# A change to a kernel

A Trainium2 kernel in raw Bass. Each change is traced through the code before it is run; then its result is given, and at the end why.

## The inputs

From the reference program:

~~~python
D_MODEL = 1024
BATCH = 1
SEQ = 512
DEPTH = 2
DEC_BATCH = 8
DEC_SEQ = 8
PAST_LEN = 4096
PAGE_SIZE = 128
N_MIXERS = 2
N_LAYERS_A = (DEPTH + 1) // 2
N_LAYERS_B = DEPTH // 2
PLE_DIM = 256
CONV_W = 4
D_RNN = 1536
N_BLOCKS_A = 6
BLOCK_A = D_RNN // N_BLOCKS_A
LRU_C = 8.0
INNER_M = 2 * D_MODEL
N_HEADS_M = 4
HEAD_DIM_M = INNER_M // N_HEADS_M
QKV_BLOCK = 4
N_QKV_BLOCKS = INNER_M // QKV_BLOCK
CHUNK_M = 64
D_FF = ((8 * D_MODEL + 3 * 256 - 1) // (3 * 256)) * 256
EPS = 1e-6
kernel_name = "hybrid_rglru_mlstm_decoder_step"
~~~

The reference program's inputs, by name, type and shape:

~~~text
x_prompt: float32 [1, 512, 1024]
x_sample: float32 [8, 8, 1024]
state_rglru_conv: float32 [1, 8, 3, 1536]
state_rglru_h: float32 [1, 8, 1536]
state_mlstm_conv: float32 [1, 8, 3, 2048]
state_mlstm_C: float32 [1, 8, 4, 512, 512]
state_mlstm_n: float32 [1, 8, 4, 512]
state_mlstm_m: float32 [1, 8, 4]
p_prompt: float32 [2, 1, 512, 256]
p_sample: float32 [2, 8, 8, 256]
norm_mix: float32 [2, 1024]
norm_ffn: float32 [2, 1024]
norm_final: float32 [1024]
rg_w_in: float32 [1, 1024, 3072]
rg_conv_w: float32 [1, 4, 1536]
rg_conv_b: float32 [1, 1536]
rg_w_r: float32 [1, 6, 256, 256]
rg_b_r: float32 [1, 1536]
rg_w_i: float32 [1, 6, 256, 256]
rg_b_i: float32 [1, 1536]
rg_lambda: float32 [1, 1536]
rg_w_out: float32 [1, 1536, 1024]
ml_w_in: float32 [1, 1024, 4096]
ml_conv_w: float32 [1, 4, 2048]
ml_conv_b: float32 [1, 2048]
ml_w_q: float32 [1, 512, 4, 4]
ml_w_k: float32 [1, 512, 4, 4]
ml_w_v: float32 [1, 512, 4, 4]
ml_w_gates: float32 [1, 6144, 8]
ml_b_gates: float32 [1, 8]
ml_norm: float32 [1, 2048]
ml_w_out: float32 [1, 2048, 1024]
ffn_w_up: float32 [2, 1024, 5632]
ffn_w_down: float32 [2, 2816, 1024]
ple_w_proj: float32 [2, 256, 1024]
ple_w_gate: float32 [2, 1024, 1024]
ple_b_gate: float32 [2, 1024]
~~~

## The kernel

This version passes the check below. Parts that the changes do not touch are left out, as marked.

~~~python
import itertools
from contextlib import ExitStack, contextmanager
import concourse.bass as bass
from concourse import mybir
F32 = mybir.dt.float32
F32R = mybir.dt.float32r
ALU = mybir.AluOpType
ACT = mybir.ActivationFunctionType
ds = bass.ds
P = 128
D_MODEL, SEQ, DEC_B, DEC_S = 1024, 512, 8, 8
N_STOK = DEC_B * DEC_S
# ... lines 13 to 19 stand in the diff
CX, CR, CI, CF = D_MODEL // P, D_RNN // P, INNER // P, D_FF // P
GROUPS = [(0, 8), (8, 8), (16, 6)]
EPS = 1e-6
SEG = TAIL + DEC_S
XB0 = TAIL + SEQ
# ... lines 25 to 31 left out
FIRST = 1
UNITS = 8
CSLOTS = 6
# ... lines 35 to 54 left out
def head_order(h):
    if h == 0:
        order = [("v0", (4,)), ("v1", (5,)), ("v2", (6,)), ("v3", (7,)), ("v4", (0,)),
                 ("q0", (1,)), ("q1", (4,)), ("q2", (5,)), ("q3", (6,)), ("qs", (7,)), ("gates", (2, 3)), ("vs", (0, 1)), ("gate_rows", (2, 3)),
                 ("k0", (4,)), ("k1", (5,)), ("k2", (6,)), ("k3", (7,)), ("ks", (4,)), ("sc0", (2,)), ("sc13", (3,)), ("sc2s", (1,)),
                 ("cols", (0,)), ("sel0", (4,)), ("sel1", (5,)), ("sel2", (6,))]
    else:
        order = [("sel0", (4,)), ("sel1", (5,)), ("sel2", (6,)), ("v0", (7,)), ("v1", (0,)), ("v2", (2,)), ("v3", (3,)), ("v4", (4,)),
                 ("q0", (5,)), ("q1", (6,)), ("q2", (7,)), ("q3", (0,)), ("qs", (1,)), ("hs", (2, 3)), ("vs", (4, 5)),
                 ("k0", (6,)), ("k1", (7,)), ("k2", (0,)), ("k3", (1,)), ("ks", (2,)), ("sc0", (3,)), ("sc13", (2,)), ("sc2s", (1,))]
    order += [("st", (0, 7)), ("r0", (4,)), ("r1", (5,)), ("r2", (6,)), ("r3", (7,)), ("u0", UNIT_BANKS), ("u1", UNIT_BANKS),
              ("pv0", (2,)), ("pv1", (3,)), ("u2", UNIT_BANKS), ("pv2", (1,)), ("pv3", (2,)),
              ("n0", (0,)), ("u3", UNIT_BANKS), ("den", (3,)), ("ds", (1,)), ("u4", UNIT_BANKS), ("cp0", (2,)),
              ("u5", UNIT_BANKS), ("cp1", (3,)), ("u6", UNIT_BANKS), ("cp2", (1,)), ("n1", (0,)), ("u7", UNIT_BANKS),
              ("cp3", (2,)), ("cn", (3,)), ("nt", (1,))]
    return [(h - 1 if name == "hs" else h, name, banks) for name, banks in order]
PIECES = [piece for h in range(HEADS) for piece in head_order(h)] + [(HEADS - 1, "hs", (4, 5, 6))]
BANKS = {(h, name): banks for h, name, banks in PIECES}
DONE = {(h, name): i + 1 for i, (h, name, _) in enumerate(PIECES)}
def at(h, name):
    return BANKS[h, name][0]
FREED = {(h, name, b): sum(b in banks for _, _, banks in PIECES[:i + 1])
         for i, (h, name, own) in enumerate(PIECES) for b in own}
# ... lines 78 to 81 left out
    def __init__(self, step=1):
        self.step, self.at, self.k, self.j, self.per = step, 0, 0, None, 0
# ... lines 84 to 97 left out
def loop(eng, n, per):
    with eng.Fori(0, n) as j:
        Tally.looped = per
        for t, p in per.items():
            t.j, t.per, t.k = j, p, 0
        yield j
        for t, p in per.items():
            assert t.k == p, (t.k, p)
            t.j, t.k, t.at = None, 0, t.at + p * n
        Tally.looped = None
def hybrid_trunk(nc, I, O):
    ctx = ExitStack()
    with ctx:
        def sb_in(stack, name, shape, dt=F32):
            return stack.enter_context(nc.sbuf_tensor(name, shape, dt))
# ... lines 113 to 126 left out
        X = sb("X", [P, CX, T])
        RSTD = sb("RSTD", [P, T])
        SQUARE_SUM = sb("SQUARE_SUM", [P, 2, T])
        SQUARES = sb("SQUARES", [P, 2, T])
        IDENT = sb("IDENT", [P, P])
        ONES = sb("ONES", [P, P])
        VECS1 = sb("VECS1", [P, P])
        VECS2 = sb("VECS2", [P, P])
        LAM8 = sb("LAM8", [P, 3, CR])
        EPS_COL = sb("EPS_COL", [P, 1])
# ... lines 137 to 151 left out
        M_OLD = sb("M_OLD", [HEADS, DEC_B])
        GATE_BIAS = sb("GATE_BIAS", [HEADS, 2])
        M_OUT = sb("M_OUT", [HEADS, 1 + DEC_B])
        KEY_COLS = sb("KEY_COLS", [P, len(TOKEN_TILES), 8])
# ... lines 156 to 162 stand in the diff
            W_LO = sb_in(pw, "W_LO", [P, 4, 2, 256], F32R)
        with ExitStack() as pc:
            C_HALVES = sb_in(pc, "C_HALVES", [P, CSLOTS, 2, HD])
        with ExitStack() as pr:
            KEY_W_STACK = sb_in(pr, "KEY_W_STACK", [HEADS, 2, P])
            rowt = lambda n: sb_in(pr, n, [HEADS, T])
            I_ROW, F_ROW, ABS_F, LOG_F, B_SUM, A_ROW, KEY_W_ROW, M_ROW, RUN_MASK, RUN_NEG = map(
                rowt, ("I_ROW", "F_ROW", "ABS_F", "LOG_F", "B_SUM", "A_ROW", "KEY_W_ROW", "M_ROW", "RUN_MASK", "RUN_NEG"))
# ... lines 171 to 179 stand in the diff
            Y_ROWS = sb_in(p1, "Y_ROWS", [P, 2, D_MODEL])
            RG_ROWS = sb_in(p1, "RG_ROWS", [36, D_RNN])
            ML_ROWS = sb_in(p1, "ML_ROWS", [27, INNER])
# ... lines 183 to 192 stand in the diff
            TANH_T = sb_in(p0, "TANH_T", [P, 2, T])
            A_PAD = sb_in(p0, "A_PAD", [P, 2, WSCAN])
            U_PAD = sb_in(p0, "U_PAD", [P, 2, WSCAN])
            H_PAD = sb_in(p0, "H_PAD", [P, 2, WSCAN])
# ... lines 197 to 203 left out
            RG_IN_ROWS = sb_in(pl, "RG_IN_ROWS", [32, D_RNN])
            ML_IN_ROWS = sb_in(pl, "ML_IN_ROWS", [24, INNER])
# ... lines 206 to 212 stand in the diff
        with ExitStack() as p2:
            above(p2, "weights2", 24)
# ... lines 215 to 246 left out
        ps = ctx.enter_context(nc.psum_tensor("ps", [P, 8, 512], F32))
        psv = ps[:, :, :].rearrange("p (s m h) n -> p s m h n", s=2, m=2)
# ... lines 249 to 253 left out
        psum_freed = [sem("psum0_freed"), sem("psum1_freed")]
# ... lines 255 to 258 left out
        act_step, dve_step, pool_step = sem("act_step"), sem("dve_step"), sem("pool_step")
        x_ready = sem("x_ready")
        xn_hi = sem("xn_hi")
        xn_ready = sem("xn_ready")
# ... lines 263 to 268 left out
        pads_ready, conv_done, xc_hi, xc_ready = sem("pads_ready"), sem("conv_done", FIRST), sem("xc_hi", FIRST), sem("xc_ready")
        tails_out, h_out = sem("tails_out", FIRST), sem("h_out", FIRST)
        gelu_done, s_ready, a_ready = sem("gelu_done"), sem("s_ready"), sem("a_ready")
        v_in, v_ready, scan_done = sem("v_in"), sem("v_ready"), sem("scan_done", FIRST)
        y_ready, y_hi, y_lo = sem("y_ready"), sem("y_hi"), sem("y_lo", FIRST)
# ... lines 274 to 281 left out
        piece_done = sem("piece_done")
        bank_freed = [sem(f"bank{i}_freed") for i in range(8)]
# ... lines 284 to 290 left out
        c_stored = [sem(f"c_stored{i}", 16 * FIRST) for i in range(CSLOTS)]
        fv_ready, sd_ready, h_done = sem("fv_ready"), sem("sd_ready"), sem("h_done")
# ... lines 293 to 305 stand in the diff
        def tight(t):
            return t[:, :, 0:SEQ], t[:, :, SEQ:T].rearrange("p m (b t) -> p m b t", b=DEC_B)
# ... lines 308 to 311 left out
        def _(sp):
# ... lines 313 to 326 left out
            def rg_slab(src, own, dve_own):
                if dve_own is None:
                    sp.wait_ge(lo_ready, own + RING)
# ... lines 330 to 341 left out
            def rg_block_slab(n, src):
                own, dve_own = freed_by(n - 4) if n >= 4 else (n - 3, None)
# ... lines 344 to 365 left out
            def ffn(layer):
                up, down = I["ffn_w_up"][layer], I["ffn_w_down"][layer]
                for g0, gn in GROUPS:
                    with loop(sp, gn // 2, {lo_t: 8}) as j:
                        for off in (0, D_FF):
                            for k in range(4):
                                slab(w_slab(up, k, ds(j * 256 + off + g0 * P, 256)))
                    ks = gn // 2
                    with loop(sp, 1 if ks % 2 else 2, {lo_t: ks * (4 if ks % 2 else 2)}) as j:
                        for m in range(4 if ks % 2 else 2):
                            for k in range(ks):
                                slab(w_slab(down, g0 // 2 + k, ds(j * 512 + m * 256, 256)))
            def ple(layer):
                for m in range(4):
                    slab(w_slab(I["ple_w_proj"][layer], 0, slice(m * 256, m * 256 + 256)))
                with loop(sp, 2, {lo_t: 8}) as j:
                    for m in range(2):
                        for k in range(4):
                            slab(w_slab(I["ple_w_gate"][layer], k, ds(j * 512 + m * 256, 256)))
# ... lines 385 to 468 left out
            for i, (t0, n) in enumerate(TOKEN_TILES):
                sp.wait_ge(out_rows, i + 1)
                dst = O["y_prompt"][0, t0:t0 + n, :] if t0 < SEQ else O["y_sample"].rearrange("b t d -> (b t) d")
# ... lines 472 to 480 left out
        def _(pool):
            slabs, step, conv_t, sq_t, misc = Tally(), Tally(), Tally(), Tally(), Tally()
            uses = [Tally(), Tally()]
            scans, ys = Tally(), Tally()
# ... lines 485 to 582 left out
            def ffn(gh=G_HI, gl=G_LO):
                for g, (g0, gn) in enumerate(GROUPS):
                    with loop(pool, gn // 2, {slabs: 8, ys: 1}) as j:
                        for k in range(8):
                            split_lo()
                        pool.wait_ge(y_hi, ys.adv())
                        g_lo(j, gh, gl, GATED)
                    ks = gn // 2
                    n = 4 if ks % 2 else 2
                    with loop(pool, 4 // n, {slabs: ks * n}) as j:
                        for k in range(ks * n):
                            split_lo()
            def ple(clear, last):
                for k in range(4):
                    split_lo()
                misc.adv()
                next_norm()
                pool.wait_ge(acc_clear, clear)
                for j in (range(2) if last else (None,)):
                    if last:
                        body(j)
                    else:
                        with loop(pool, 2, {slabs: 8, sq_t: 2}) as j:
                            body(j)
# ... lines 607 to 613 left out
            def link(ins):
                ins.then_inc(pool_step, 1)
                pool.wait_ge(pool_step, step.adv())
# ... lines 617 to 724 left out
        def _(act):
            slabs, step, sq_t, misc, jobs = Tally(), Tally(), Tally(), Tally(), Tally()
            raw_t = [Tally(16) for _ in range(4)]
            uses = [Tally(), Tally()]
            xr, blk, conv_t = Tally(), Tally(), Tally()
            phase = [0]
            def link(ins):
                ins.then_inc(act_step, 1)
                act.wait_ge(act_step, step.adv())
# ... lines 734 to 746 left out
            def prep(c0, gain, hi, norm=True):
# ... lines 748 to 756 left out
                if norm:
                    before = sq_t.adv() - 1
# ... lines 759 to 762 left out
            def std(s):
                uses[s].adv()
                act.wait_ge(misc_done, misc.adv() + FIRST)
                act.activation(RSTD[:, :].rearrange("p (h n) -> p h n", h=2), ps[:, 4 * s:4 * s + 2, 0:HALF_T], ACT.Sqrt,
                               bias=EPS_COL[:, :], scale=1.0 / D_MODEL).then_inc(psum_freed[s], 1)
# ... lines 768 to 806 left out
            def xc_split(s):
                act.wait_ge(conv_done, s + 1 + FIRST)
# ... lines 809 to 812 left out
                act.activation(XC_HI[:, :, SEQ:T].rearrange("p m (b t) -> p m b t", b=DEC_B),
                               x[:, :, XB0:XB0 + DEC_B * SEG].rearrange("p m (b t) -> p m b t", b=DEC_B)[:, :, :, 0:DEC_S],
                               ACT.Copy).then_inc(xc_hi, 1)
            def gelu(s):
                act.wait_ge(psum_freed[1], psum_base[1] + g_use(s))
                act.activation(GELU_T[:, :, :], GELU_T[:, :, :], ACT.Gelu_apprx_tanh).then_inc(gelu_done, 1)
# ... lines 819 to 833 stand in the diff
                for m in range(2):
                    c = 2 * b + m
                    ins = act.activation(TANH_T[:, m, :], R_GATE[:, m, :], ACT.Tanh, scale=LAM8[:, 0, c:c + 1])
# ... lines 837 to 849 left out
            def y_split(b):
                act.wait_ge(y_ready, b + 1)
                act.activation(Y_HI[:, 2 * b:2 * b + 2, :], Y_F32[:, :, :], ACT.Copy).then_inc(y_hi, 1)
# ... lines 853 to 900 left out
            def ffn(last_out, gh):
                for g, (g0, gn) in enumerate(GROUPS):
                    with loop(act, gn // 2, {**split_per(8), jobs: 8, uses[0]: 1, uses[1]: 1, blk: 1}) as j:
                        for k in range(4):
                            split_hi()
                        b = blk.adv()
                        act.wait_ge(psum_freed[0], uses[0].adv())
                        stand_alone(act)
                        act.activation(GATE[:, :, :], GATE[:, :, :], ACT.Silu).then_inc(silu_done, 1)
                        for k in range(4):
                            split_hi()
                        jobs.adv(8)
                        uses[1].adv()
                        act.wait_ge(y_ready, b)
                        stand_alone(act)
                        act.activation(gh[:, ds(2 * j, 2), :], GATED[:, :, :], ACT.Copy).then_inc(y_hi, 1)
                    ks = gn // 2
                    n = 4 if ks % 2 else 2
                    lastg = g == len(GROUPS) - 1
                    with loop(act, 4 // n, {**split_per(ks * n), jobs: ks * n, uses[0]: n // 2, uses[1]: n // 2,
                                            xr: n if lastg else 0}) as j:
                        for m in range(n):
                            for k in range(ks):
                                split_hi()
                            jobs.adv(ks)
                            uses[m % 2].adv()
                            if lastg:
                                prep(4 * j + 2 * m, None, last_out, norm=False)
            def ple(layer, P_HI, P_PROJ, gain, dst, acc0):
                act.wait_ge(misc_done, misc.adv() + FIRST)
                act.activation(P_HI[:, :, 0:SEQ], ps[:, 0:4:2, 0:SEQ], ACT.Copy)
                act.activation(P_HI[:, :, SEQ:T], ps[:, 1:4:2, 0:N_STOK], ACT.Copy).then_inc(pt_hi, 1)
                uses[0].adv()
                for m in range(4):
                    split_hi()
# ... lines 936 to 942 stand in the diff
                        for k in range(4):
                            split_hi()
                        act.wait_ge(slab_used, jobs.adv(4) + 2 * RING)
                        stand_alone(act)
                        s = (m + 1) % 2
                        uses[s].adv()
# ... lines 949 to 956 stand in the diff
                            act.wait_ge(acc_ready, sq_t.adv() - 1)
                            act.activation(SQUARES[:, :, :], X[:, ds(4 * j + 2 * m, 2), :], ACT.Square).then_inc(sq_ready, 1)
                        else:
                            prep(4 * j + 2 * m, gain, dst)
# ... lines 961 to 970 left out
            def ml_pads(n):
                if n:
                    act.wait_ge(conv_done, RG_N + n + FIRST)
                act.activation(XM_PAD[:, :, XB0:XB0 + DEC_B * SEG].rearrange("p m (b t) -> p m b t", b=DEC_B)[:, :, :, 0:TAIL],
                               ML_CONV_IN[:, 2 * n:2 * n + 2, :].rearrange("p m (b t) -> p m b t", b=DEC_B), ACT.Copy).then_inc(pads_ready, 1)
# ... lines 976 to 1158 left out
            act.wait_ge(misc_done, misc.adv(2) + FIRST)
            act.activation(RSTD_COLS[:, 0:4], ps[:, 4, 0:4], ACT.Sqrt, bias=EPS_COL[:, :], scale=1.0 / D_MODEL)
            act.activation(RSTD_COLS[0:N_STOK, 4:5], ps[0:N_STOK, 4, 4:5], ACT.Sqrt, bias=EPS_COL[0:N_STOK, :], scale=1.0 / D_MODEL)\
                .then_inc(psum_freed[1], 1)
        @block.vector
        def _(dve):
            step, misc, jobs, hi_t, blk = Tally(), Tally(), Tally(), Tally(), Tally()
            uses = [Tally(), Tally()]
            ys = Tally()
            def link(ins):
                ins.then_inc(dve_step, 1)
                dve.wait_ge(dve_step, step.adv())
            def xn_lo(c0, gain, hi, lo):
                dve.wait_ge(xn_hi, hi_t.adv())
                if gain is None:
                    dve.tensor_tensor(lo[:, ds(c0, 2), :], X[:, ds(c0, 2), :], hi[:, ds(c0, 2), :].bitcast(F32),
                                      ALU.subtract).then_inc(xn_ready, 1)
                    return
                for m in range(2):
                    ins = dve.scalar_tensor_tensor(
# ... lines 1179 to 1193 stand in the diff
                for k in range(CONV_W):
                    for m in range(2):
                        o = dst[:, m, 0:WCONV]
                        wk = V[:, ds(cw + k * per + c0 + m, 1)]
# ... lines 1198 to 1206 left out
            def rstd(s):
                dve.wait_ge(psum_freed[s], uses[s].adv())
                misc.adv()
                dve.reciprocal(RSTD[:, :], RSTD[:, :]).then_inc(std_ready, 1)
# ... lines 1211 to 1213 left out
            for i, (t0, n) in enumerate(TOKEN_TILES):
                s = i % 2
                dve.wait_ge(misc_done, misc.adv() + FIRST)
# ... lines 1217 to 1256 left out
            def rg_lo(s, k):
# ... lines 1258 to 1260 left out
                dve.tensor_tensor(W_LO[:, w], W_RAW[:, w], W_HI[:, w].bitcast(F32), ALU.subtract).then_inc(lo_dve, 1)
            def rg_conv(s):
                dve.wait_ge(slab_used, rg_slabs(s) + 4 + 2 * RING)
                dve.wait_ge(tails_out, s + FIRST)
                evac_padded(XB_PAD, 0)
                dve.wait_ge(psum_freed[0], psum_base[0] + xb_use(s))
# ... lines 1267 to 1271 left out
            def rg_xc_lo(s):
                dve.wait_ge(xc_hi, s + 1 + FIRST)
                xp, xs = xc_seg(s)
                hp, hs = tight(XC_HI)
                lp, ls = tight(XC_LO)
                dve.tensor_tensor(lp, xp, hp.bitcast(F32), ALU.subtract)
                dve.tensor_tensor(ls, xs, hs.bitcast(F32), ALU.subtract).then_inc(xc_ready, 1)
            def rg_gate(s, end):
# ... lines 1280 to 1286 stand in the diff
                ip, is_ = tight(I_GATE)
                dve.tensor_tensor(ip, ip, xp, ALU.mult)
# ... lines 1289 to 1291 left out
            def rg_root(b):
                dve.wait_ge(a_ready, b + 1)
                flat = lambda t: t[:, :, :].rearrange("p m t -> p (m t)")
                dve.scalar_tensor_tensor(flat(TANH_T), flat(A_SQUARE), 1.0, flat(TANH_T), ALU.add, ALU.mult).then_inc(v_in, 1)
            def rg_scan(b):
# ... lines 1297 to 1303 left out
                dve.wait_ge(h_out, b + FIRST)
# ... lines 1305 to 1309 left out
                dve.wait_ge(scan_done, b + 1 + FIRST)
# ... lines 1311 to 1344 left out
            jobs.adv(RG_SLABS)
            blk.adv(RG_N)
            uses[0].adv(2 * RG_N)
# ... lines 1348 to 1355 stand in the diff
                    dve.nop().then_inc(x_ready, 1)
            for m in range(4):
                add_to_x(OUT_SLABS[m], m % 2, 2 * m, True)
                xn_lo(2 * m, G_FFN, A_HI, A_LO)
            rstd(1)
# ... lines 1361 to 1383 stand in the diff
                                xn_lo(4 * j + 2 * m, None, hi, lo)
            def ple(layer, P_HI, P_LO, P_PROJ, gain, hi, lo):
                dve.wait_ge(misc_done, misc.adv() + FIRST)
                dve.wait_ge(pt_hi, layer + 1)
# ... lines 1388 to 1390 left out
                dve.nop().then_inc(psum_freed[0], 1)
# ... lines 1392 to 1395 left out
                with loop(dve, 2, {jobs: 8, uses[0]: 1, uses[1]: 1, hi_t: 0 if hi is None else 2, step: 2,
                                   xf: 2 if hi is None else 0}) as j:
                    for m in range(2):
                        s = (m + 1) % 2
                        jobs.adv(4)
                        dve.wait_ge(psum_freed[s], uses[s].adv())
                        c0 = 4 * j + 2 * m
                        link(dve.tensor_tensor(GATE[:, :, :], GATE[:, :, :], P_PROJ[:, ds(c0, 2), :], ALU.mult))
                        dve.tensor_tensor(X[:, ds(c0, 2), :], X[:, ds(c0, 2), :], GATE[:, :, :], ALU.add).then_inc(x_ready, 1)
# ... lines 1405 to 1472 left out
            def square_mean(h, parts):
                dve.wait_ge(piece_done, DONE[h, "hs"])
                for bank, c0, t0, n in parts:
                    dve.tensor_tensor(SCALE_F[:, t0:t0 + n], SCALE_F[:, t0:t0 + n], ps[:, bank, c0:c0 + n], ALU.mult)\
                        .then_inc(bank_freed[bank], 1)
                for bank, *_ in parts:
                    dve.wait_ge(bank_freed[bank], FREED[h, "hs", bank])
                dve.nop().then_inc(fv_ready, 1)
# ... lines 1481 to 1494 left out
            for h in range(HEADS):
# ... lines 1496 to 1522 left out
                def update(u):
                    g, kc = divmod(u, 4)
                    dve.wait_ge(piece_done, DONE[h, f"u{u}"])
                    for j in range(4):
                        b, slot = 4 * g + j, (2 * UNITS * h + 2 * u + j // 2) % CSLOTS
# ... lines 1528 to 1570 left out
                dve.wait_ge(bank_freed[3], FREED[h, "den", 3])
# ... lines 1572 to 1581 left out
                dve.tensor_tensor(SUMS[:, :], SUMS[:, :], K_T[:, 3, :], ALU.add).then_inc(square_sums, 1)
            def states():
                for s, srcs in ((0, ((RG_ROWS[:, :].rearrange("p (b n) -> p b n", b=3), ps[0:36, 0:3, :]),)),
# ... lines 1585 to 1587 left out
                    dve.wait_ge(misc_done, misc.adv() + FIRST)
                    uses[s].adv()
                    for dst, src in srcs:
                        for half in range(2):
                            dve.wait_ge(cp_stored[half], 16 * HEADS)
                        dve.tensor_copy(dst, src).then_inc(states_out, 1)
                    dve.wait_ge(states_out, 1 + so[0])
                    so[0] += 1
                    dve.nop().then_inc(psum_freed[s], 1)
# ... lines 1597 to 1618 stand in the diff
                            xn_lo(4 * j + 2 * m, G_FFN + 8, A_HI, A_LO)
            rstd(1)
            dve.wait_ge(std_ready, stds.adv())
            ffn(A_HI, A_LO)
            ple(1, P_HI, P_LO, P_PROJ, None, None, None)
            dve.wait_ge(psum_freed[1], uses[1].adv())
# ... lines 1625 to 1628 left out
            for i, (t0, n) in enumerate(TOKEN_TILES):
                s = i % 2
                if i:
                    dve.wait_ge(misc_done, misc.adv() + FIRST)
# ... lines 1633 to 1637 left out
                dve.nop().then_inc(psum_freed[s], 1)
        @block.tensor
        def _(pe):
# ... lines 1641 to 1643 left out
            def use(s):
# ... lines 1645 to 1651 stand in the diff
                    if before:
                        before(i)
                    if own:
                        pe.wait_ge(lo_dve, dve_slabs.adv())
                    else:
                        pe.wait_ge(lo_ready, slabs.adv() + RING)
# ... lines 1658 to 1671 stand in the diff
                pe.wait_ge(acc_ready, acc)
                for h in range(2):
# ... lines 1674 to 1681 stand in the diff
                        norm(1, acc)
                    pe.wait_ge(xn_ready, xn0 + i + 1)
                return before
# ... lines 1685 to 1699 left out
            for c in range(CR):
                pe.transpose(ps[:, 5, c * 32:c * 32 + 32], RG_IN_ROWS[:, c * P:c * P + P], IDENT[0:32, 0:32])
# ... lines 1702 to 1739 stand in the diff
                use(s)
# ... lines 1741 to 1747 stand in the diff
                    for i, (t0, n) in enumerate(TOKEN_TILES):
                        dst = ps[:, 2 * c, t0:t0 + n] if t0 < SEQ else ps[:, 2 * c + 1, 0:n]
                        ins = pe.transpose(dst, P_ROWS[0:n, i, c * P:c * P + P], IDENT[0:n, 0:n])
# ... lines 1751 to 1760 stand in the diff
                    use(1)
                    pe.wait_ge(acc_ready, acc)
                    for i, (t0, n) in enumerate(TOKEN_TILES):
# ... lines 1764 to 1776 stand in the diff
                    if FREED[h, name, b] > 1:
                        pe.wait_ge(bank_freed[b], FREED[h, name, b] - 1)
# ... lines 1779 to 1913 left out
            def numerators(h):
# ... lines 1915 to 1921 left out
                own = IDENT[:, :].rearrange("p (j x) -> p j x", j=4)[:, :, 0:DEC_S]
# ... lines 1923 to 1929 left out
            def square_sum(h, parts):
                take(h, "hs")
                pe.wait_ge(square_sums, h + 1)
                for bank, c0, t0, n in parts:
                    ins = pe.matmul(ps[:, bank, c0:c0 + n], ONES[:, :], SUMS[:, t0:t0 + n], start=True, stop=True)
                done(h, "hs", ins)
# ... lines 1936 to 1991 left out
            def states():
# ... lines 1993 to 2001 left out
                pe.wait_ge(bank_freed[1], FREED[HEADS - 1, "ds", 1])
                pe.wait_ge(bank_freed[3], FREED[HEADS - 1, "cn", 3])
# ... lines 2004 to 2006 left out
            y0 = y_done[0]
            for g in range(2):
                if g:
                    states()
# ... lines 2011 to 2032 stand in the diff
         ("rg_conv_p", (1, 1, 3, 1536)), ("rg_h_p", (1, 1, 1536)), ("ml_conv_p", (1, 1, 3, 2048)),
# ... lines 2034 to 2042 left out
    arrays, ins, outs = {}, {}, {}
# ... lines 2044 to 2046 left out
        ins[name] = nc.dram_tensor(f"in_{name}_dram", a.shape, _mybir.dt.from_np(a.dtype), kind="ExternalInput").ap()
# ... lines 2048 to 2052 left out
~~~

## The check

Each version is built for the chip and then run in the instruction-level simulator with its race detector on. The run must end, and the outputs must be finite and agree with the reference within bounds. A version can fail by a data race, a semaphore race, a deadlock, NaN or inf, wrong values, a read of memory that it has not written, or a refusal by the build. The simulator fills memory that was never written with NaN and refuses most reads of bytes that still belong to an earlier tile.

## Change 1, to the kernel above

~~~diff
--- before.py
+++ after.py
@@ -13,7 +13,9 @@
 GROUP_T = N_STOK // 2
 T = SEQ + N_STOK
 HALF_T = T // 2
-HALF_TP = SEQ - HALF_T
+WIDE = 320
+REST = T - WIDE
+REST_P = SEQ - WIDE
 D_RNN, INNER, D_FF, PLE = 1536, 2048, 2816, 256
 CONV_W, TAIL = 4, 3
 HEADS, HD = 4, 512
@@ -156,7 +158,6 @@
         KEY_WEIGHTS = sb("KEY_WEIGHTS", [P, 2, HEADS])
         def above(stack, name, kb):
             sb_in(stack, name, [P, kb * 256])
-        kb36 = [P, CX, T]
         with ExitStack() as pw:
             W_RAW = sb_in(pw, "W_RAW", [P, 4, 2, 256])
             W_HI = sb_in(pw, "W_HI", [P, 4, 2, 256], F32R)
@@ -171,9 +172,12 @@
             A_START = F_ROW
         with ExitStack() as p1:
             above(p1, "weights1", 24)
-            A_HI, A_LO = sb_in(p1, "A_HI", kb36, F32R), sb_in(p1, "A_LO", kb36, F32R)
-            G_HI, G_LO = sb_in(p1, "G_HI", kb36, F32R), sb_in(p1, "G_LO", kb36, F32R)
-            B_HI, B_LO = sb_in(p1, "B_HI", kb36, F32R), sb_in(p1, "B_LO", kb36, F32R)
+            A_PARTS = sb_in(p1, "A_PARTS", [P, 2, CX, T], F32R)
+            G_PARTS = sb_in(p1, "G_PARTS", [P, 2, CX, T], F32R)
+            B_PARTS = sb_in(p1, "B_PARTS", [P, 2, CX, T], F32R)
+            A_HI, A_LO = A_PARTS[:, 0], A_PARTS[:, 1]
+            G_HI, G_LO = G_PARTS[:, 0], G_PARTS[:, 1]
+            B_HI, B_LO = B_PARTS[:, 0], B_PARTS[:, 1]
             GATE = sb_in(p1, "GATE", [P, 2, T])
             GATED = sb_in(p1, "GATED", [P, 2, T])
             P_ROWS = sb_in(p1, "P_ROWS", [P, len(TOKEN_TILES), PLE])
@@ -183,10 +187,12 @@
             N_ROWS = sb_in(p1, "N_ROWS", [P, 2, P])
         with ExitStack() as p0:
             above(p0, "weights0", 24 + 36)
-            Y_HI, Y_LO = sb_in(p0, "Y_HI", [P, CR, T], F32R), sb_in(p0, "Y_LO", [P, CR, T], F32R)
+            Y_PARTS = sb_in(p0, "Y_PARTS", [P, 2, CR, T], F32R)
+            Y_HI, Y_LO = Y_PARTS[:, 0], Y_PARTS[:, 1]
             XB_PAD = sb_in(p0, "XB_PAD", [P, 2, WPAD + 1])
             XC_PADS = [sb_in(p0, f"XC_PAD{i}", [P, 2, WPAD + 1]) for i in range(2)]
-            XC_HI, XC_LO = sb_in(p0, "XC_HI", [P, 2, T], F32R), sb_in(p0, "XC_LO", [P, 2, T], F32R)
+            XC_PARTS = sb_in(p0, "XC_PARTS", [P, 2, 2, T], F32R)
+            XC_HI, XC_LO = XC_PARTS[:, 0], XC_PARTS[:, 1]
             GELU_T = sb_in(p0, "GELU_T", [P, 2, T])
             R_GATE = sb_in(p0, "R_GATE", [P, 2, T])
             I_GATE = sb_in(p0, "I_GATE", [P, 2, T])
@@ -206,7 +212,8 @@
         with ExitStack() as pj:
             above(pj, "weightsj", 24 + 36)
             P_PROJ = sb_in(pj, "P_PROJ", [P, CX, T])
-            P_HI, P_LO = sb_in(pj, "P_HI", [P, 2, T], F32R), sb_in(pj, "P_LO", [P, 2, T], F32R)
+            P_PARTS = sb_in(pj, "P_PARTS", [P, 2, 2, T], F32R)
+            P_HI, P_LO = P_PARTS[:, 0], P_PARTS[:, 1]
         with ExitStack() as pf:
             above(pf, "weightsf", 24 + 72)
             X_GAIN = sb_in(pf, "X_GAIN", [P, CX, T])
@@ -293,13 +300,21 @@
         states_out, xf_ready = sem("states_out"), sem("xf_ready")
         G_MIX, G_FFN, C_RCW, C_RCB, C_BR, C_BI, C_LAM = 0, 16, 32, 80, 92, 104, 116
         C_MCW, C_MCB, C_MN, C_PB, C_NF = 0, 64, 80, 96, 112
-        def pair4(t):
-            return t.rearrange("p m (h n) -> p (m h) n", h=2)
-        def pair5(t):
-            return t.rearrange("p m (h n) -> p m h n", h=2)
-        def psum4(s):
-            return ps[:, 4 * s:4 * s + 4, 0:HALF_T]
-        RB = RSTD[:, :].rearrange("p (h n) -> p h n", h=2).unsqueeze(1).broadcast_to([P, 2, 2, HALF_T])
+        def wide(t):
+            return t[:, :, 0:WIDE]
+        def rest(t):
+            return t[:, :, WIDE:T]
+        def ps_wide(s):
+            return ps[:, 4 * s:4 * s + 4:2, 0:WIDE]
+        def ps_rest(s):
+            return ps[:, 4 * s + 1:4 * s + 4:2, 0:REST]
+        def ps_parts(s):
+            return ps[:, 4 * s + 1:4 * s + 4:2, :].rearrange("p m (l n) -> p m n l", l=2)
+        def ps_more(s):
+            return ps[:, 4 * s + 1:4 * s + 4:2, REST:2 * REST]
+        R_WIDE = RSTD[:, 0:WIDE].unsqueeze(1).broadcast_to([P, 2, WIDE])
+        R_REST = RSTD[:, WIDE:T].unsqueeze(1).broadcast_to([P, 2, REST])
+        RB = RSTD[:, :].unsqueeze(1).broadcast_to([P, 2, T])
         def padded(t, width, seg, lead, pre):
             return (t[:, :, pre:pre + SEQ],
                     t[:, :, pre + SEQ:pre + SEQ + DEC_B * seg].rearrange("p m (b t) -> p m b t", b=DEC_B)[:, :, :, lead:lead + DEC_S])
@@ -819,15 +834,17 @@
             def gate_r(b, end, slot):
                 act.wait_ge(slab_used, end + 2 * RING)
                 for m in range(2):
-                    ins = act.activation(R_GATE[:, m].rearrange("p (h n) -> p h n", h=2), psv[:, slot, m, :, 0:HALF_T],
-                                         ACT.Sigmoid, bias=VECS1[:, C_BR + 2 * b + m:C_BR + 2 * b + m + 1])
+                    bias = VECS1[:, C_BR + 2 * b + m:C_BR + 2 * b + m + 1]
+                    act.activation(R_GATE[:, m, 0:WIDE], psv[:, slot, m, 0, 0:WIDE], ACT.Sigmoid, bias=bias)
+                    ins = act.activation(R_GATE[:, m, WIDE:T], psv[:, slot, m, 1, 0:REST], ACT.Sigmoid, bias=bias)
                 ins.then_inc(psum_freed[slot], 1)
             def gate_i(b, end, slot):
                 act.wait_ge(slab_used, end + 2 * RING)
                 act.wait_ge(scan_done, b + FIRST)
                 for m in range(2):
-                    ins = act.activation(I_GATE[:, m].rearrange("p (h n) -> p h n", h=2), psv[:, slot, m, :, 0:HALF_T],
-                                         ACT.Sigmoid, bias=VECS1[:, C_BI + 2 * b + m:C_BI + 2 * b + m + 1])
+                    bias = VECS1[:, C_BI + 2 * b + m:C_BI + 2 * b + m + 1]
+                    act.activation(I_GATE[:, m, 0:WIDE], psv[:, slot, m, 0, 0:WIDE], ACT.Sigmoid, bias=bias)
+                    ins = act.activation(I_GATE[:, m, WIDE:T], psv[:, slot, m, 1, 0:REST], ACT.Sigmoid, bias=bias)
                 ins.then_inc(psum_freed[slot], 1)
             def decays(b, r_slot, r_done):
                 act.wait_ge(psum_freed[r_slot], psum_base[r_slot] + r_done)
@@ -936,7 +953,8 @@
                     s = (m + 1) % 2
                     uses[s].adv()
                     act.wait_ge(slab_used, jobs.adv() + 2 * RING)
-                    act.activation(pair4(P_PROJ[:, 2 * m:2 * m + 2, :]), psum4(s), ACT.Copy).then_inc(psum_freed[s], 1)
+                    act.activation(wide(P_PROJ[:, 2 * m:2 * m + 2, :]), ps_wide(s), ACT.Copy)
+                    act.activation(rest(P_PROJ[:, 2 * m:2 * m + 2, :]), ps_rest(s), ACT.Copy).then_inc(psum_freed[s], 1)
                 act.wait_ge(acc_clear, acc0)
                 def body(j):
                     for m in range(2):
@@ -949,8 +967,9 @@
                         act.wait_ge(x_ready, xr.now())
                         stand_alone(act)
                         for c in range(2):
-                            ins = act.activation(GATE[:, c].rearrange("p (h n) -> p h n", h=2), psv[:, s, c, :, 0:HALF_T],
-                                                 ACT.Sigmoid, bias=VECS2[:, ds(C_PB + 8 * layer + 2 * m + c + 4 * j, 1)])
+                            bias = VECS2[:, ds(C_PB + 8 * layer + 2 * m + c + 4 * j, 1)]
+                            act.activation(GATE[:, c, 0:WIDE], psv[:, s, c, 0, 0:WIDE], ACT.Sigmoid, bias=bias)
+                            ins = act.activation(GATE[:, c, WIDE:T], psv[:, s, c, 1, 0:REST], ACT.Sigmoid, bias=bias)
                         ins.then_inc(psum_freed[s], 1)
                         if dst is None:
                             act.wait_ge(x_ready, xr.adv())
@@ -1179,15 +1198,18 @@
                         lo[:, ds(c0 + m, 1), :], X[:, ds(c0 + m, 1), :], VECS1[:, ds(gain + c0 + m, 1)],
                         hi[:, ds(c0 + m, 1), :].bitcast(F32), ALU.mult, ALU.subtract)
                 ins.then_inc(xn_ready, 1)
+            def scaled(dst, s):
+                link(dve.tensor_reduce(rest(dst), ps_parts(s), mybir.AxisListType.X, ALU.add))
+                dve.tensor_tensor(wide(dst), ps_wide(s), R_WIDE, ALU.mult)
+                return dve.tensor_tensor(rest(dst), rest(dst), R_REST, ALU.mult)
             def evac_padded(dst, s):
                 R = RSTD[:, :]
-                dve.tensor_tensor(dst[:, :, TAIL:TAIL + HALF_T], psv[:, s, :, 0, 0:HALF_T],
-                                  R[:, 0:HALF_T].unsqueeze(1).broadcast_to([P, 2, HALF_T]), ALU.mult)
-                dve.tensor_tensor(dst[:, :, TAIL + HALF_T:XB0], psv[:, s, :, 1, 0:HALF_TP],
-                                  R[:, HALF_T:SEQ].unsqueeze(1).broadcast_to([P, 2, HALF_TP]), ALU.mult)
+                dve.tensor_tensor(dst[:, :, TAIL:TAIL + WIDE], ps_wide(s), R_WIDE, ALU.mult)
+                dve.tensor_tensor(dst[:, :, TAIL + WIDE:XB0], psv[:, s, :, 1, 0:REST_P],
+                                  R[:, WIDE:SEQ].unsqueeze(1).broadcast_to([P, 2, REST_P]), ALU.mult)
                 dve.tensor_tensor(
                     dst[:, :, XB0:XB0 + DEC_B * SEG].rearrange("p m (b t) -> p m b t", b=DEC_B)[:, :, :, TAIL:SEG],
-                    psv[:, s, :, 1, HALF_TP:HALF_T].rearrange("p m (b t) -> p m b t", b=DEC_B),
+                    psv[:, s, :, 1, REST_P:REST].rearrange("p m (b t) -> p m b t", b=DEC_B),
                     R[:, SEQ:T].rearrange("p (b t) -> p b t", b=DEC_B).unsqueeze(1).broadcast_to([P, 2, DEC_B, DEC_S]),
                     ALU.mult).then_inc(psum_freed[s], 1)
             def conv(src, dst, c0, V, cw, cb, per):
@@ -1280,7 +1302,7 @@
                 dve.wait_ge(slab_used, end + 2 * RING)
                 if s:
                     dve.wait_ge(y_ready, s)
-                dve.tensor_tensor(pair5(GELU_T[:, :, :]), psv[:, 1, :, :, 0:HALF_T], RB, ALU.mult).then_inc(psum_freed[1], 1)
+                scaled(GELU_T, 1).then_inc(psum_freed[1], 1)
             def rg_input(b):
                 dve.wait_ge(s_ready, b + 1)
                 xp, xs = xc_seg(b)
@@ -1348,8 +1370,10 @@
             uses[1].adv(2 * RG_N)
             def add_to_x(n_slabs, s, c0, ready):
                 dve.wait_ge(slab_used, jobs.adv(n_slabs) + 2 * RING)
-                xx = pair4(X[:, ds(c0, 2), :])
-                dve.tensor_tensor(xx, xx, psum4(s), ALU.add).then_inc(psum_freed[s], 1)
+                xx = X[:, ds(c0, 2), :]
+                link(dve.tensor_tensor(rest(xx), rest(xx), ps_rest(s), ALU.add))
+                dve.tensor_tensor(wide(xx), wide(xx), ps_wide(s), ALU.add)
+                dve.tensor_tensor(rest(xx), rest(xx), ps_more(s), ALU.add).then_inc(psum_freed[s], 1)
                 u = uses[s].adv()
                 if ready:
                     dve.wait_ge(psum_freed[s], u)
@@ -1361,23 +1385,25 @@
             dve.wait_ge(std_ready, stds.adv())
             def ffn(hi, lo):
                 for g, (g0, gn) in enumerate(GROUPS):
-                    with loop(dve, gn // 2, {jobs: 8, uses[0]: 1, uses[1]: 1, blk: 1, ys: 1, step: 1}) as j:
+                    with loop(dve, gn // 2, {jobs: 8, uses[0]: 1, uses[1]: 1, blk: 1, ys: 1, step: 3}) as j:
                         b = blk.adv()
                         y = ys.adv()
                         dve.wait_ge(slab_used, jobs.adv(4) + 2 * RING)
-                        dve.tensor_tensor(pair5(GATE[:, :, :]), psv[:, 0, :, :, 0:HALF_T], RB, ALU.mult).then_inc(psum_freed[0], 1)
+                        scaled(GATE, 0).then_inc(psum_freed[0], 1)
                         uses[0].adv()
                         dve.wait_ge(slab_used, jobs.adv(4) + 2 * RING)
                         dve.wait_ge(silu_done, y)
                         dve.wait_ge(y_lo, b - 1 + FIRST)
-                        link(dve.tensor_tensor(pair5(GATED[:, :, :]), psv[:, 1, :, :, 0:HALF_T], pair5(GATE[:, :, :]), ALU.mult))
+                        link(dve.tensor_reduce(rest(GATED), ps_parts(1), mybir.AxisListType.X, ALU.add))
+                        dve.tensor_tensor(wide(GATED), ps_wide(1), wide(GATE), ALU.mult)
+                        link(dve.tensor_tensor(rest(GATED), rest(GATED), rest(GATE), ALU.mult))
                         dve.nop().then_inc(psum_freed[1], 1)
                         uses[1].adv()
-                        dve.tensor_tensor(pair5(GATED[:, :, :]), pair5(GATED[:, :, :]), RB, ALU.mult).then_inc(y_ready, 1)
+                        dve.tensor_tensor(GATED[:, :, :], GATED[:, :, :], RB, ALU.mult).then_inc(y_ready, 1)
                     ks = gn // 2
                     n = 4 if ks % 2 else 2
                     last = g == len(GROUPS) - 1
-                    with loop(dve, 4 // n, {jobs: ks * n, uses[0]: n // 2, uses[1]: n // 2, hi_t: n if last else 0}) as j:
+                    with loop(dve, 4 // n, {jobs: ks * n, uses[0]: n // 2, uses[1]: n // 2, step: n, hi_t: n if last else 0}) as j:
                         for m in range(n):
                             add_to_x(ks, m % 2, 4 * j + 2 * m, last)
                             if last:
@@ -1597,22 +1623,26 @@
             for g in range(2):
                 if g:
                     states()
-                with loop(dve, 2, {jobs: 8, uses[0]: 1, uses[1]: 1, blk: 2, ys: 2}) as j:
+                with loop(dve, 2, {jobs: 8, uses[0]: 1, uses[1]: 1, blk: 2, ys: 2, step: 1}) as j:
                     for m in range(2):
                         b = blk.adv()
                         y = ys.adv()
                         dve.wait_ge(slab_used, jobs.adv(4) + 2 * RING)
                         dve.wait_ge(y_ready, b - 1)
-                        dve.tensor_tensor(pair5(GATE[:, :, :]), psv[:, m, :, :, 0:HALF_T], RB, ALU.mult).then_inc(psum_freed[m], 1)
+                        if m:
+                            dve.tensor_tensor(wide(GATE), ps_wide(1), R_WIDE, ALU.mult)
+                            dve.tensor_tensor(rest(GATE), ps_rest(1), R_REST, ALU.mult).then_inc(psum_freed[1], 1)
+                        else:
+                            scaled(GATE, 0).then_inc(psum_freed[0], 1)
                         uses[m].adv()
                         dve.wait_ge(silu_done, y)
                         dve.wait_ge(y_lo, b - 1 + FIRST)
                         dve.tensor_tensor(GATED[:, :, :], GATE[:, :, :], XC[:, ds(8 * g + 4 * j + 2 * m, 2), :], ALU.mult)\
                             .then_inc(y_ready, 1)
                 if not g:
-                    square_mean(HEADS - 1, [(4 + i, 288, 192 * i, 192) for i in range(3)])
+                    square_mean(HEADS - 1, [(b, c0, 192 * i, 192) for i, (b, c0) in enumerate(((4, WIDE), (5, REST), (6, WIDE)))])
                     normalise(HEADS - 1)
-                with loop(dve, 2, {jobs: 8, uses[0]: 1, uses[1]: 1, **({hi_t: 2} if g else {})}) as j:
+                with loop(dve, 2, {jobs: 8, uses[0]: 1, uses[1]: 1, step: 2, **({hi_t: 2} if g else {})}) as j:
                     for m in range(2):
                         add_to_x(4, m, 4 * j + 2 * m, bool(g))
                         if g:
@@ -1645,7 +1675,7 @@
                 before = uses[s].adv() - 1
                 if not is_zero(before):
                     pe.wait_ge(psum_freed[s], before)
-            def job(s, pairs, operand, before=None, first=0, last=None, own=False):
+            def job(s, pairs, operand, before=None, first=0, last=None, own=False, plain=False):
                 if first == 0:
                     use(s)
                 for i in range(first, pairs if last is None else last):
@@ -1658,14 +1688,23 @@
                     w = phase[0] % 4
                     phase[0] += 1
                     for k in range(2):
-                        hi, lo = operand(2 * i + k)
+                        x = operand(2 * i + k)
+                        hi, lo = x[:, 0, :], x[:, 1, :]
+                        opens, closes = i == 0 and k == 0, i == pairs - 1 and k == 1
                         for m in range(2):
                             wc = slice(m * P, m * P + P)
-                            for q, (a, x) in enumerate(((W_HI, hi), (W_HI, lo), (W_LO, hi))):
-                                for h in range(2):
-                                    ins = pe.matmul(ps[:, 4 * s + 2 * m + h, 0:HALF_T], a[:, w, k, wc], x[:, h * HALF_T:h * HALF_T + HALF_T],
-                                                    start=i == 0 and k == 0 and q == 0,
-                                                    stop=i == pairs - 1 and k == 1 and q == 2)
+                            w_hi, w_lo = W_HI[:, w, k, wc], W_LO[:, w, k, wc]
+                            wide, rest = ps[:, 4 * s + 2 * m, 0:WIDE], ps[:, 4 * s + 2 * m + 1, 0:REST]
+                            both = ps[:, 4 * s + 2 * m + 1, 0:2 * REST].rearrange("p (l n) -> p l n", l=2)
+                            pe.matmul(wide, w_hi, hi[:, 0:WIDE], start=opens, stop=False)
+                            pe.matmul(wide, w_hi, lo[:, 0:WIDE], start=False, stop=False)
+                            if plain:
+                                pe.matmul(rest, w_hi, hi[:, WIDE:T], start=opens, stop=False)
+                                pe.matmul(rest, w_hi, lo[:, WIDE:T], start=False, stop=False)
+                            else:
+                                pe.matmul(both, w_hi, x[:, :, WIDE:T], start=opens, stop=closes, skip_group_check=True)
+                            pe.matmul(wide, w_lo, hi[:, 0:WIDE], start=False, stop=closes)
+                            ins = pe.matmul(rest, w_lo, hi[:, WIDE:T], start=False, stop=closes, skip_group_check=not plain)
                     ins.then_inc(slab_used, 1)
             def norm(s, acc):
                 use(s)
@@ -1674,8 +1713,8 @@
                     for k in range(2):
                         ins = pe.matmul(ps[:, 4 * s + h, 0:HALF_T], ONES[:, :], SQUARE_SUM[:, k, h * HALF_T:h * HALF_T + HALF_T], start=k == 0, stop=k == 1)
                 ins.then_inc(misc_done, 1)
-            def chunks(hi, lo):
-                return lambda k: (hi[:, k, :], lo[:, k, :])
+            def chunks(parts):
+                return lambda k: parts[:, :, k, :]
             def starts(acc, xn0):
                 def before(i):
                     if i == CX // 2 - 1:
@@ -1702,38 +1741,38 @@
             for c in range(CI):
                 ins = pe.transpose(ps[:, 6, c * 24:c * 24 + 24], ML_IN_ROWS[:, c * P:c * P + P], IDENT[0:24, 0:24])
             ins.then_inc(misc_done, 1)
-            job(0, 4, chunks(A_HI, A_LO), starts(4, 0))
-            job(1, 4, chunks(A_HI, A_LO))
+            job(0, 4, chunks(A_PARTS), starts(4, 0), plain=True)
+            job(1, 4, chunks(A_PARTS))
             for s in range(1, RG_N):
-                job(0, 4, chunks(A_HI, A_LO), own=True)
+                job(0, 4, chunks(A_PARTS), own=True, plain=True)
                 pe.wait_ge(xc_ready, s)
-                job(1, 1, chunks(XC_HI, XC_LO))
-                job(0, 1, chunks(XC_HI, XC_LO))
-                job(1, 4, chunks(A_HI, A_LO))
+                job(1, 1, chunks(XC_PARTS), plain=True)
+                job(0, 1, chunks(XC_PARTS), plain=True)
+                job(1, 4, chunks(A_PARTS))
             pe.wait_ge(xc_ready, RG_N)
-            job(0, 1, chunks(XC_HI, XC_LO))
-            job(1, 1, chunks(XC_HI, XC_LO))
+            job(0, 1, chunks(XC_PARTS), plain=True)
+            job(1, 1, chunks(XC_PARTS), plain=True)
             y_wait = lambda i: pe.wait_ge(y_lo, i + 1 + FIRST)
-            job(0, 6, chunks(Y_HI, Y_LO), y_wait, last=5)
-            job(1, 6, chunks(Y_HI, Y_LO), y_wait, last=5)
-            job(0, 6, chunks(Y_HI, Y_LO), y_wait, first=5)
-            job(1, 6, chunks(Y_HI, Y_LO), y_wait, first=5)
-            job(0, 6, chunks(Y_HI, Y_LO))
-            job(1, 6, chunks(Y_HI, Y_LO))
+            job(0, 6, chunks(Y_PARTS), y_wait, last=5)
+            job(1, 6, chunks(Y_PARTS), y_wait, last=5)
+            job(0, 6, chunks(Y_PARTS), y_wait, first=5)
+            job(1, 6, chunks(Y_PARTS), y_wait, first=5)
+            job(0, 6, chunks(Y_PARTS))
+            job(1, 6, chunks(Y_PARTS))
             y_done = [6]
-            def ffn(hi, lo, gh, gl, acc, xn0):
+            def ffn(x, g_parts, acc, xn0):
                 for g, (g0, gn) in enumerate(GROUPS):
                     if g == 0:
-                        job(0, 4, chunks(hi, lo), starts(acc, xn0))
-                        job(1, 4, chunks(hi, lo))
+                        job(0, 4, chunks(x), starts(acc, xn0))
+                        job(1, 4, chunks(x))
                     with loop(pe, gn // 2 - (g == 0), {slabs: 8, uses[0]: 1, uses[1]: 1}) as j:
                         for s in range(2):
-                            job(s, 4, chunks(hi, lo))
+                            job(s, 4, chunks(x))
                     ks = gn // 2
                     n = 4 if ks % 2 else 2
                     with loop(pe, 4 // n, {slabs: ks * n, uses[0]: n // 2, uses[1]: n // 2}) as j:
                         for m in range(n):
-                            job(m % 2, ks, chunks(gh, gl), lambda i: pe.wait_ge(y_lo, y_done[0] + i + 1 + FIRST))
+                            job(m % 2, ks, chunks(g_parts), lambda i: pe.wait_ge(y_lo, y_done[0] + i + 1 + FIRST))
                     y_done[0] += ks
             def turn_out(i):
                 (t0, n), s = TOKEN_TILES[i], i % 2
@@ -1741,7 +1780,7 @@
                 for c in range(CX):
                     ins = pe.transpose(ps[0:n, 4 * s + c // 4, (c % 4) * P:(c % 4) * P + P], X_GAIN[:, c, t0:t0 + n], IDENT[:, :])
                 ins.then_inc(misc_done, 1)
-            def ple(layer, P_HI, P_LO, hi, lo, acc, xn0):
+            def ple(layer, x, acc, xn0):
                 pe.wait_ge(p_loaded, 32 * (layer + 1))
                 use(0)
                 for c in range(2):
@@ -1751,10 +1790,10 @@
                 ins.then_inc(misc_done, 1)
                 pe.wait_ge(pt_ready, layer + 1)
                 for m in range(4):
-                    job((m + 1) % 2, 1, chunks(P_HI, P_LO))
+                    job((m + 1) % 2, 1, chunks(P_PARTS), plain=True)
                 with loop(pe, 2, {slabs: 8, uses[0]: 1, uses[1]: 1}) as j:
                     for m in range(2):
-                        job((m + 1) % 2, 4, chunks(hi, lo), lambda i: pe.wait_ge(xn_ready, xn0 + i + 1))
+                        job((m + 1) % 2, 4, chunks(x), lambda i: pe.wait_ge(xn_ready, xn0 + i + 1), plain=True)
                 if layer:
                     pe.wait_ge(xf_ready, 4)
                     turn_out(0)
@@ -1764,13 +1803,13 @@
                         for k in range(2):
                             ins = pe.matmul(ps[0:n, 4, i:i + 1], SQUARE_SUM[:, k, t0:t0 + n], ONES[:, 0:1], start=k == 0, stop=k == 1)
                     ins.then_inc(misc_done, 1)
-            ffn(A_HI, A_LO, G_HI, G_LO, 8, 4)
-            ple(0, P_HI, P_LO, A_HI, A_LO, None, 8)
-            job(0, 4, chunks(B_HI, B_LO), starts(12, 12))
-            job(1, 4, chunks(B_HI, B_LO))
+            ffn(A_PARTS, G_PARTS, 8, 4)
+            ple(0, A_PARTS, None, 8)
+            job(0, 4, chunks(B_PARTS), starts(12, 12), plain=True)
+            job(1, 4, chunks(B_PARTS), plain=True)
             with loop(pe, 3, {slabs: 8, uses[0]: 1, uses[1]: 1}) as j:
                 for s in range(2):
-                    job(s, 4, chunks(B_HI, B_LO))
+                    job(s, 4, chunks(B_PARTS), plain=True)
             taken = [0]
             def take(h, name):
                 for b in BANKS[h, name]:
@@ -2011,22 +2050,22 @@
                 if g == 0:
                     for b in range(4):
                         pe.wait_ge(bank_freed[b], max(n for (_, _, at), n in FREED.items() if at == b))
-                    job(0, 4, chunks(A_HI, A_LO), lambda i: pe.wait_ge(xn_ready, 16 + i + 1))
-                    square_sum(HEADS - 1, [(4 + i, 288, 192 * i, 192) for i in range(3)])
+                    job(0, 4, chunks(A_PARTS), lambda i: pe.wait_ge(xn_ready, 16 + i + 1))
+                    square_sum(HEADS - 1, [(b, c0, 192 * i, 192) for i, (b, c0) in enumerate(((4, WIDE), (5, REST), (6, WIDE)))])
                     pe.wait_ge(bank_freed[7], FREED[HEADS - 1, "u7", 7])
-                    job(1, 4, chunks(A_HI, A_LO))
-                    for s in range(2):
-                        job(s, 4, chunks(A_HI, A_LO))
+                    job(1, 4, chunks(A_PARTS), plain=True)
+                    job(0, 4, chunks(A_PARTS))
+                    job(1, 4, chunks(A_PARTS), plain=True)
                 else:
                     with loop(pe, 2, {slabs: 8, uses[0]: 1, uses[1]: 1}) as j:
                         for s in range(2):
-                            job(s, 4, chunks(A_HI, A_LO))
+                            job(s, 4, chunks(A_PARTS), plain=s == 1)
                 with loop(pe, 2, {slabs: 8, uses[0]: 1, uses[1]: 1}) as j:
                     for s in range(2):
-                        job(s, 4, chunks(B_HI, B_LO), lambda i: pe.wait_ge(y_lo, y0 + 4 * g + i + 1 + FIRST))
+                        job(s, 4, chunks(B_PARTS), lambda i: pe.wait_ge(y_lo, y0 + 4 * g + i + 1 + FIRST))
             y_done[0] += 8
-            ffn(A_HI, A_LO, G_HI, G_LO, 16, 20)
-            ple(1, P_HI, P_LO, A_HI, A_LO, 20, 24)
+            ffn(A_PARTS, G_PARTS, 16, 20)
+            ple(1, A_PARTS, 20, 24)
             for i in range(1, len(TOKEN_TILES)):
                 turn_out(i)
 _OUTS = [("y_prompt", (1, 512, 1024)), ("y_sample", (8, 8, 1024)),
~~~

### Trace

**Step 1. Hunks in order.**
- Constants: T=576, WIDE=320, REST=256, REST_P=192; `HALF_TP` goes, `HALF_T`=288 stays.
- `kb36` goes. A, G, B, Y, XC and P hi/lo pairs become one `*_PARTS` tensor each, with the old names as views.
- Helpers: `wide`, `rest`, `ps_wide`, `ps_rest`, `ps_parts`, `ps_more`, `R_WIDE`, `R_REST`, flat `RB`; `pair4`, `pair5`, `psum4` go.
- ACT: `gate_r`, `gate_i`, the P_PROJ copy and the PLE sigmoid split into 320 and 256 columns.
- DVE: `scaled`, `evac_padded`, `rg_gate`, `add_to_x`, FFN, z gates; new `step` counts; `square_mean` columns.
- PE: `job` has a `plain` flag and a 512-column `both` matmul; callers, `square_sum` and `ffn`/`ple` signatures change.

**Step 2. Do the views keep addresses?** `A_HI` was 8·576·4 = 18432 bytes and `A_LO` followed it; `A_PARTS` is 36864 bytes. Y is 2·27648, XC and P are 2·4608 each. Each pair was allocated side by side, so totals and later offsets are unchanged. `A_PARTS[:, 0]` has shape [P,8,576], and writers still write through `A_HI`/`A_LO`, which are the bytes `parts[:, :, k, :]` reads. Partition remains dim 0. The step between hi and lo is 4608 elements (6912 for Y), inside 16 bits.

**Step 3. The matmul shapes.** `both` is bank 4s+2m+1, columns 0:512, exactly 2 KiB; its moving operand is [P,2,256]. `wide` is 320 columns in bank 4s+2m. Each output stays in one bank. `wide` and `rest` inside `job` are locals and hide the helpers only there.

**Step 4. Do the accumulation flags hold?** For pair 0, k 0, m 0: `wide` starts its even bank. `both` starts the odd bank, clearing bits and overwriting all 512 columns: W_HI·hi in 0:256 and W_HI·lo in 256:512. Then `rest` with W_LO adds into 0:256 without start. For a middle pair nothing starts and all add. At the last pair `both` carries stop and `rest` still adds after it; the Trainium skill's PSUM page says `last_mm` has no effect on the hardware, and `skip_group_check=True` stands on both lines. In plain form `rest` starts once, then two adds follow. The two halves sum to hi·hi + hi·lo + lo·hi. The split Y job keeps `opens` at i=0 and `closes` at i=5.

**Step 5. Does each reader match its job form?**
- XB `job(0,...,plain=True)`: `evac_padded` reads columns 0:192 and 192:256 of the odd banks; tokens 320..511 and the 64 sample tokens. Match.
- Gelu `job(1, 4, chunks(A_PARTS))`: `scaled(GELU_T, 1)` sums both halves. Match.
- XC jobs plain; both sigmoid readers take 0:REST. Match.
- Y jobs, FFN down and B output jobs not plain; `add_to_x` adds `ps_rest` and `ps_more`. Match.
- FFN up not plain; DVE reduces parts for s=0 and s=1. Match.
- PLE projection and gate plain; ACT reads 0:REST. Match.
- The mLSTM input jobs are all plain; their evacuation is left out, with `evac_padded` the printed helper for that form.
- z jobs: s=0 parts, s=1 plain, in g=0 by explicit calls and in g=1 by `plain=s == 1`; DVE uses `scaled` for m=0 and `ps_rest(1)` for m=1. Match.

**Step 6. Are the reduce operands legal?** `ps_parts` views the odd banks as [P,2,256,2], reducing the last axis into fp32 [P,2,256] in SBUF. There is one PSUM tensor input, and each `tensor_tensor` has one PSUM input at most. All start at partition 0, so the different-quadrant hazard does not arise. The argument order of `tensor_reduce` cannot be confirmed from printed lines.

**Step 7. Same-engine dependencies.** The VectorE page warns that DRAIN does not protect read-after-write. In `scaled` the reduce writes `rest(dst)`, `link` waits, then the multiply reads it. In `add_to_x` the first add to `rest(xx)` is linked before the `ps_more` add. In FFN the rest reduce is linked, then wide multiply, then linked rest multiply; its completion comes behind the wide multiply on the strict FIFO, so `GATED * RB` and the `nop` release both follow. The reduce into GATED sits after `y_lo, b - 1 + FIRST`, so the earlier block's reader is finished.

**Step 8. Counts of `step`.** FFN up: `scaled` 1, reduce 1, multiply 1 = 3, declared 3. FFN down: n calls of `add_to_x`, declared n (4, 4 and 2 or 4 alike by the same n). z loop: m=0 one, m=1 none, declared 1. B loop: two, declared 2. The rg calls and the first four `add_to_x` lie outside loops. `loop` asserts equality, and all agree. The `psum_freed` increments stay one per job.

**Step 9. Who releases PSUM early?** `scaled` increments on its last instruction, after the two PSUM reads on the same queue. ACT increments only on the m=1 rest activation. `add_to_x` increments on the last PSUM read.

**Step 10. The `hs` columns.** Square sums go to bank 4 columns 320:512, bank 5 columns 256:448, bank 6 columns 320:512. Following z `job(1, ..., plain=True)` writes 0:320 in banks 4 and 6 and 0:256 in 5 and 7: disjoint. Its start clears bits, not data. A non-plain form would have overwritten bank 5; hence the flag.

**Step 11. Can the later B `job(1)` overwrite bank 5 first?** It is not plain and writes bank 5 columns 0:512, while DVE reads 256:448 in `square_mean`. `use(1)` is met by the z evacuation, before `square_mean`; the y_lo waits are met before it too. Neither closes the question. The other route is the weights: PE waits `lo_ready`, whose slabs need ACT's hi split. ACT must supply the square root that `normalise` needs, and its lines are left out. If ACT took that root after the B loop's 16 splits, PE's second `job(0)` would need `add_to_x`, which follows `normalise`; ACT would be held by the four-slot weight ring near slab 12, a deadlock in the passing version. So the root, and its `fv_ready` wait, most likely precede the B splits. `fv_ready` is incremented after the `bank_freed` waits for those reads. This orders the overwrite, by inference.

**Step 12. Removed names.** No printed line after the change uses `pair4`, `pair5`, `psum4`, `HALF_TP` or `kb36`. Left-out lines cannot be checked.

**Step 13. Forecast.** No certain fault was found: forms, columns, counts and links agree. The riskiest access is the B job's `both` write over bank 5 columns 256:448, closed by the ACT weight-split chain behind `dve.nop().then_inc(fv_ready, 1)`, partly inferred. Next come rules on the overlapping group. A pass is expected; a data race at bank 5 is the leading alternative.

Verdict before the run: it passes the check (chance of passing: 77 in 100).

### Result

The version passed the check. It also gave the right result on a Trainium2 chip.

## Why change 1 passed

A near version failed with a data race:

~~~text
PsumBankConflict: PSUM bank conflict (core 0): DVE READ(ps) and the earlier PE WRITE(ps) both use PSUM bank 0, partitions 0-31, and nothing orders them: the earlier instruction is PE instruction #6860 and engine DVE is only synchronized with PE instructions through #6857.
Prior Instruction I-14486 :  PE Matmult out=[dt.float32@ps_set+320:[[4096, 128], [1, 192]]] in=[dt.float32@SUMS_set+384:[[576, 128], [1, 192]], dt.float32@ONES_set:[[128, 128], [1, 128]]] start_tensor_calc=True stop_tensor_calc=True tile_size=(128, 128) tile_position=(0, 0)  update:S[piece_done]++1
[cut]
~~~

From that version to this one:

~~~diff
--- before.py
+++ after.py
@@ -71,5 +71,5 @@
               ("cp3", (2,)), ("cn", (3,)), ("nt", (1,))]
     return [(h - 1 if name == "hs" else h, name, banks) for name, banks in order]
-PIECES = [piece for h in range(HEADS) for piece in head_order(h)] + [(HEADS - 1, "hs", (4, 6, 0))]
+PIECES = [piece for h in range(HEADS) for piece in head_order(h)] + [(HEADS - 1, "hs", (4, 5, 6))]
 BANKS = {(h, name): banks for h, name, banks in PIECES}
 DONE = {(h, name): i + 1 for i, (h, name, _) in enumerate(PIECES)}
@@ -1624,5 +1624,5 @@
                 if g:
                     states()
-                with loop(dve, 2, {jobs: 8, uses[0]: 1, uses[1]: 1, blk: 2, ys: 2, step: 2}) as j:
+                with loop(dve, 2, {jobs: 8, uses[0]: 1, uses[1]: 1, blk: 2, ys: 2, step: 1}) as j:
                     for m in range(2):
                         b = blk.adv()
@@ -1630,5 +1630,9 @@
                         dve.wait_ge(slab_used, jobs.adv(4) + 2 * RING)
                         dve.wait_ge(y_ready, b - 1)
-                        scaled(GATE, m).then_inc(psum_freed[m], 1)
+                        if m:
+                            dve.tensor_tensor(wide(GATE), ps_wide(1), R_WIDE, ALU.mult)
+                            dve.tensor_tensor(rest(GATE), ps_rest(1), R_REST, ALU.mult).then_inc(psum_freed[1], 1)
+                        else:
+                            scaled(GATE, 0).then_inc(psum_freed[0], 1)
                         uses[m].adv()
                         dve.wait_ge(silu_done, y)
@@ -1637,5 +1641,5 @@
                             .then_inc(y_ready, 1)
                 if not g:
-                    square_mean(HEADS - 1, [(b, WIDE, 192 * i, 192) for i, b in enumerate((4, 6, 0))])
+                    square_mean(HEADS - 1, [(b, c0, 192 * i, 192) for i, (b, c0) in enumerate(((4, WIDE), (5, REST), (6, WIDE)))])
                     normalise(HEADS - 1)
                 with loop(dve, 2, {jobs: 8, uses[0]: 1, uses[1]: 1, step: 2, **({hi_t: 2} if g else {})}) as j:
@@ -2046,15 +2050,15 @@
                 if g == 0:
                     for b in range(4):
-                        pe.wait_ge(bank_freed[b], max(n for (h, name, at), n in FREED.items() if at == b and (h, name) != (HEADS - 1, "hs")))
+                        pe.wait_ge(bank_freed[b], max(n for (_, _, at), n in FREED.items() if at == b))
                     job(0, 4, chunks(A_PARTS), lambda i: pe.wait_ge(xn_ready, 16 + i + 1))
-                    square_sum(HEADS - 1, [(b, WIDE, 192 * i, 192) for i, b in enumerate((4, 6, 0))])
+                    square_sum(HEADS - 1, [(b, c0, 192 * i, 192) for i, (b, c0) in enumerate(((4, WIDE), (5, REST), (6, WIDE)))])
                     pe.wait_ge(bank_freed[7], FREED[HEADS - 1, "u7", 7])
-                    job(1, 4, chunks(A_PARTS))
-                    for s in range(2):
-                        job(s, 4, chunks(A_PARTS))
+                    job(1, 4, chunks(A_PARTS), plain=True)
+                    job(0, 4, chunks(A_PARTS))
+                    job(1, 4, chunks(A_PARTS), plain=True)
                 else:
                     with loop(pe, 2, {slabs: 8, uses[0]: 1, uses[1]: 1}) as j:
                         for s in range(2):
-                            job(s, 4, chunks(A_PARTS))
+                            job(s, 4, chunks(A_PARTS), plain=s == 1)
                 with loop(pe, 2, {slabs: 8, uses[0]: 1, uses[1]: 1}) as j:
                     for s in range(2):
~~~

The tightest place is the last `square_sum`, which PE issues between `job(0, 4, chunks(A_PARTS), ...)` and `job(1, 4, chunks(A_PARTS), plain=True)`. After the first z job, DVE may read banks 0 to 3, because its `slab_used` wait covers only that job. Issued there, and with no further wait on DVE, the sums must therefore stay out of those banks.

The near version put its third part in bank 0. The message shows that matmul at `ps_set+320`, PE #6860, while DVE was synchronized only through #6857. The DVE read is likely the z evacuation `scaled(GATE, m)` with m=0.

Here `((4, WIDE), (5, REST), (6, WIDE))` keeps the sums in the other half. DVE next reads banks 4 to 6 after job(1)'s `slab_used`, and PE issues that job after the sums. MATMULs complete in order (skill).

The sums must then survive the two z jobs that write banks 4 to 7. Plain form writes columns 0:320 of banks 4 and 6, and 0:256 of bank 5, clear of 320:512 and 256:448. A non-plain job would write bank 5 columns 0:512. The start flag clears bits, not data (skill).

The deciding rule, from the message and the PSUM page: two engines' accesses to one bank and quadrant must be ordered, even at disjoint columns.

The trace in hindsight. The forecast was right. Step 10 found the columns and the need for `plain=True`, but no step asked whether DVE could be reading the banks while `square_sum` writes them, which is what broke the near version.

False: step 2, "The step between hi and lo is 4608 elements (6912 for Y)"; for XC and P it is 1152. Step 8, "(4, 4 and 2 or 4 alike by the same n)"; ks is 4, 4, 3, so n is 2, 2, 4. Step 9, "ACT increments only on the m=1 rest activation"; the P_PROJ rest copy increments for every m, and `std` increments too.

Steps 5 and 11 rested on left-out lines, step 11 on an inferred chain. The pass settles the builder doubt in step 6 and the group doubt in step 13, and that bank 5 showed no race.

To carry over. When a small PSUM result is parked beside another job's output, check both its columns against later writes and its bank against any engine still released to read that bank when the small matmul issues.
